# A change to a kernel

A Trainium2 kernel in raw Bass. Each change is traced through the code before it is run; then its result is given, and at the end why.

## The inputs

From the reference program:

~~~python
D_MODEL = 1024
BATCH = 1
SEQ = 256
DEPTH = 2
CHUNK = 64
D_CONV = D_MODEL // 4
CONV_WIDTH = 31
SB_HEAD_DIM = 64
D_SB = D_MODEL // 2
N_SB_HEADS = D_SB // SB_HEAD_DIM
RET_HEAD_DIM = 64
D_RET = D_MODEL // 4
N_RET_HEADS = D_RET // RET_HEAD_DIM
D_MIX = D_CONV + D_SB + D_RET
D_IN_PROJ = 2 * D_CONV + 3 * D_SB + 4 * D_RET
D_FF = ((8 * D_MODEL // 3 + 127) // 128) * 128
Q_BLOCK = 128
ROPE_BASE = 10000.0
EPS = 1e-6
GRID_W = 64
CTX_LEN = 256
N_HEADS = 8
Q_LORA = 384
KV_LORA = 256
QK_NOPE = 64
QK_ROPE = 32
V_HEAD = 64
ATTN_SCALE = (QK_NOPE + QK_ROPE) ** -0.5
HY_WIDTH = 512
HY_EMB = 17
HY_FILTER_HIDDEN = 64
HY_DECAY_MIN = -math.log(1e-2) / 1.5
HY_DECAY_MAX = -math.log(1e-2) / 0.3
D_FF_2 = 2816
N_EXPERTS = 8
TOP_K = 2
N_DENSE = (DEPTH + 1) // 2
N_MOE = DEPTH // 2
KV_START = Q_LORA
HY_START = KV_START + KV_LORA + QK_ROPE
GATE_START = HY_START + 3 * HY_WIDTH
IN_COLS = GATE_START + 2 * D_MODEL
_drawn_inputs = setup_inputs
def setup_inputs(seed=0):
    out = dict(first_inputs(seed))
    for name, value in second_inputs(seed + 1).items():
        if name != "x":
            out[name + "_2"] = value
    return out
def setup_inputs(seed=0):
    import zlib
    import numpy as np
    out = dict(_drawn_inputs(seed))
    spreads = {}
    factors = {'ffn1_norm': 2.791,
     'conv_ln_g': 4.416,
     'conv_ln_b': 5.982,
     'ret_norm_g': 5.092,
     'ffn2_norm': 4.08,
     'ctx_2': 3.856,
     'norm1_g_2': 3.638,
     'norm2_g_2': 4.852,
     'q_norm_g_2': 8.0,
     'kv_norm_g_2': 8.0,
     'w_uk_2': 2.801,
     'hy_short_b_2': 4.221,
     'hy_b1_2': 8.0,
     'hy_b2_2': 5.566,
     'hy_freq_2': 8.0,
     'hy_decay_2': 4.145,
     'final_g_2': 2.843}
    for name, (base, spread) in spreads.items():
        noise = np.random.default_rng([zlib.crc32(name.encode()), seed]).standard_normal(out[name].shape)
        drawn = base * np.exp(spread * noise) if base else spread * noise
        out[name] = __import__('jax').numpy.asarray(drawn.astype(out[name].dtype))
    for name, factor in factors.items():
        out[name] = (out[name] * factor).astype(out[name].dtype)
    return out
~~~

## The kernel

This version passes the check below. Parts that the changes do not touch are left out, as marked.

~~~python
from contextlib import ExitStack
import math
import concourse.bass as bass
from concourse import mybir
import numpy as np
F32 = mybir.dt.float32
F32R = mybir.dt.float32r
ALU = mybir.AluOpType
ACT = mybir.ActivationFunctionType
AX = mybir.AxisListType
T = 256
D = 1024
# ... lines 13 to 24 left out
SPLIT = 6
# ... lines 26 to 69 left out
    def next(self, k):
        self.seen[k] += 1
        return self.base[k] + self.seen[k]
# ... lines 73 to 88 left out
def program(nc, A, out):
    with ExitStack() as ctx:
        def sb(name, shape, dt=F32):
            return ctx.enter_context(nc.sbuf_tensor(name, shape, dt))
        def sem(name):
            return ctx.enter_context(nc.semaphore(name))
# ... lines 95 to 98 left out
        S = nc.alloc_sbuf_tensor_at("scratch", [128, 2 * SPLIT * 1024], F32, offset=split_at)
# ... lines 100 to 136 left out
        rows = S[:, 0:640].rearrange("p (a b) -> p a b", b=128)
# ... lines 138 to 147 left out
        earlier = sb("earlier", [128, NE, NE])
        small = sb("small", [128, 64])
        epsc, onec, zeroc, halfc = (small[:, 40 + i:41 + i] for i in range(4))
        def m(a, n):
            return M[:, a * 256:(a + n) * 256].rearrange("p (n t) -> p n t", t=T)
        CA, CB = m(0, 2), m(2, 2)
        QK1 = m(4, 8)
        V1 = M[:, 12 * 256:16 * 256].rearrange("p (a n) -> p a n", a=2)
        QKR = m(16, 4)
        VR = M[:, 20 * 256:22 * 256].rearrange("p (a n) -> p a n", a=2)
        GR = m(22, 2)
        rcos = M[:, 24 * 256:25 * 256]
        rsin = M[:, 25 * 256:26 * 256]
        DR = M[:, 26 * 256:32 * 256].rearrange("p (h n) -> p h n", h=4)
        VP = M[:, 32 * 256:32 * 256 + 2 * 288].rearrange("p (i n) -> p i n", i=2)
        CY = m(36, 2)
        U = m(0, 12)
# ... lines 165 to 170 stand in the diff
                                  "dve_to_act", "dve_rows", "act_done", "dve_done", "dve_to_pool", "act_to_pool")}
        dve_rows = hs["dve_rows"]
        pe_to_act, pe_to_dve, act_to_pe, act_to_dve, dve_to_pe, dve_to_act, act_done, dve_done = (
            hs[n] for n in ("pe_to_act", "pe_to_dve", "act_to_pe", "act_to_dve", "dve_to_pe", "dve_to_act",
                            "act_done", "dve_done"))
        dve_to_pool, act_to_pool = hs["dve_to_pool"], hs["act_to_pool"]
        landed = [sem(f"landed{s}") for s in range(RAW)]
        weight_high = sem("weight_high")
        weight_split = sem("weight_split")
        weight_used = sem("weight_used")
        consts_in = sem("consts_in")
# ... lines 182 to 187 stand in the diff
            return (w[0:kt * 128, n0:n0 + n].rearrange("(k p) n -> p k n", p=128), kt, n)
        def ffn_units(wg, wu, u0, wd, riders=None):
            us = []
            for kind, f in (FFN if riders is None else FFN_MOD):
                if kind == "mod":
                    at = riders[1] + f // 4 * 512
                    us.append((riders[0][f % 4 * 256:(f % 4 + 1) * 256, at:at + 512].rearrange("(k p) n -> p k n", p=128),
                               2, 512))
                elif kind == "down":
                    us.append((wd[f * 128:(f + 1) * 128, :].rearrange("p (k n) -> p k n", k=KT), KT, 128))
                else:
                    us.append(cols(wg if kind == "gate" else wu, (u0 if kind == "up" else 0) + f * 128, 128))
            return us
        def item_units(wg, wu, wd):
            us = []
            for kind, g, j in ITEM:
                n = GROUPS[g]
# ... lines 205 to 217 left out
        def in2_units(l, full):
            w = A["w_in_2"][l]
            at = ([0, 128, 256] if full else []) + KV_UNITS + ([HY0 + 128 * i for i in range(12)] if full else [])
            return [cols(w, a, 128) for a in at]
        def qkv_units(l, full):
            us = [cols(A["w_uq_2"][l], h * 96, 96, 3) for h in range(8)] if full else []
            us += [cols(A["w_uk_2"][l], j * 128, 128, 2) for j in range(4)]
            return us + [cols(A["w_uv_2"][l], j * 128, 128, 2) for j in range(4)]
        def merge_units(l):
            us = []
            for n in range(KT):
                us += [cols(A["w_in_2"][l], GATE0 + n * 128, 128), cols(A["w_in_2"][l], GATE0 + D + n * 128, 128),
                       cols(A["w_br_attn_2"][l], n * 128, 128, 4), cols(A["w_br_hy_2"][l], n * 128, 128, 4)]
# ... lines 231 to 250 left out
        MIXES = (("c0", 0, True), ("x0", 0, True), ("c1", 1, False), ("x1", 1, True))
        places2, sizes2 = {}, {}
        at = Place(2 * one.u, [2 * y for y in one.land])
        for inst, l, full in MIXES:
            phases = [("ffx", FFU), ("ffc", FFU)] if inst == "c1" else []
            phases += [(inst + "in", 18 if full else 3), (inst + "qkv", 16 if full else 8)]
            phases += [(inst + "merge", 32), (inst + "out", KT)] if full else []
# ... lines 258 to 275 left out
        for l in range(2):
            at = 0
            for k in ("ffn1_norm", "mix_norm", "ffn2_norm", "conv_b", "conv_ln_g", "conv_ln_b", "ret_norm_g"):
                at = row(l, at, vec(A[k][l]))
            at = row(l, at, A["conv_w"][l].rearrange("w (a b) -> (w a) b", b=128))
            assert at == 94
            row(2, 48 * l, vec(A["b_mod_2"][l]))
        at = 0
        for k in ("norm1_g_2", "norm2_g_2", "q_norm_g_2", "kv_norm_g_2", "hy_short_b_2", "hy_bias_2"):
            for l in range(2):
                at = row(3, at, vec(A[k][l]))
        for k in (A["final_norm"], A["final_g_2"], A["c_2"][0], A["c_ctx_2"]):
# ... lines 288 to 290 left out
        for l in range(2):
            at = row(4, at, A["hy_short_w_2"][l].rearrange("w (a b) -> (w a) b", b=128))
# ... lines 293 to 296 left out
        def _(sp):
# ... lines 298 to 306 left out
            sp.dma_start(ident[:, :], A["k_ident"]).then_inc(vectors_in, 16)
            for i, name in enumerate(("x", "ctx_2")):
                sp.dma_start(S[:, TOKENS + i * 2048:TOKENS + (i + 1) * 2048].rearrange("p (a d) -> p a d", a=2),
                             A[name][0].rearrange("(a p) d -> p a d", p=128)).then_inc(vectors_in, 16)
            for dst, src in vectors[:HALF_V]:
                sp.dma_start(dst, src).then_inc(vectors_in, 16)
            with sp.Fori(0, 2) as l:
                p = places1(l)
                w1, w2 = lay(A["ffn1_w_in"], l), lay(A["ffn1_w_out"], l)
                wm = lay(A["w_mod_2"], l)
                stream(ffn_units(w1, w1, FF, w2, (wm, 0)), p["ffn1"], FF1)
                w1, w2 = lay(A["mix_w_in"], l), lay(A["mix_w_out"], l)
                stream([cols(w1, n * 128, 128) for n in range(IN1)], p["in"], FF1)
                stream([cols(w2, n * 128, 128) for n in range(KT)], p["out"], IN1)
                w1, w2 = lay(A["ffn2_w_in"], l), lay(A["ffn2_w_out"], l)
                stream(ffn_units(w1, w1, FF, w2, (wm, MODH * 128)), p["ffn2"], KT)
            before = FF1
            def phase(name, units):
                nonlocal before
# ... lines 326 to 328 left out
            for inst, l, full in MIXES:
                if inst == "c1":
                    for nm in ("ffx", "ffc"):
                        phase(nm, ffn_units(A["ffn_w_gate_2"][0], A["ffn_w_up_2"][0], 0, A["ffn_w_down_2"][0]))
                phase(inst + "in", in2_units(l, full))
                phase(inst + "qkv", qkv_units(l, full))
                if full:
                    phase(inst + "merge", merge_units(l))
                    phase(inst + "out", [cols(A["w_out_2"][l], n * 128, 128) for n in range(KT)])
            sp.wait_ge(weight_split, OFF + moe_at.u)
            sp.wait_ge(plan_ready, 1)
            with sp.Fori(0, sp.value_load(plan[0:1, 32:33], min_val=1, max_val=ITEMS)) as i:
                e = sp.value_load(plan[0:1, bass.ds(i + 16, 1)], min_val=0, max_val=NE - 1)
                wg, wu, wd = (lay(A[k].rearrange("o e k n -> (o e) k n"), e)
                              for k in ("moe_w_gate_2", "moe_w_up_2", "moe_w_down_2"))
                stream(item_units(wg, wu, wd), place_moe(i), FFU)
        NT = 10
        @block.gpsimd
        def _(pool):
            heard = Heard("pool", hs)
            def const(dst, src):
                pool.dma_start(dst, src).then_inc(consts_in, 16)
            for dst, name in CONSTS:
                const(dst, A[name])
            const(rt[:, :, :], A["moe_router_2"][0].rearrange("(k p) e -> p k e", p=128))
# ... lines 354 to 359 stand in the diff
                                      (12032, 2, A["k_negt"]),
                                      (10370, 1, A["hy_freq_2"][l].rearrange("(a b) -> a b", b=1)),
# ... lines 362 to 367 stand in the diff
            pool.wait_ge(stored, 32)
        def bank(h):
            return W[:, h, :] if h < 4 else ACC[:, 2 * (h - 4):2 * (h - 4) + 2, :].rearrange("p a t -> p (a t)")
        SZ, SE, SN, SW = (S[:, i * 3072:(i + 1) * 3072].rearrange("p (h n) -> p h n", h=8) for i in range(4))
        fc, fsn, fs0 = (S[:, i * 512:(i + 1) * 512].rearrange("p (a f) -> p a f", a=2) for i in range(3))
        fcn = S[:, 1536:1792].rearrange("p (a f) -> p a f", a=2)
        ginv = S[:, 1792:2816].rearrange("p (f t) -> p f t", f=4)
        KF = S[:, 2816:5376].rearrange("p (f n) -> p f n", f=5)
        HH = S[:, 5888:7936].rearrange("p (a s n) -> p a s n", a=2, s=2)
        DECAY = S[:, 7936:8960]
        HSUM = S[:, 7936:8960].rearrange("p (a n) -> p a n", a=2)
        w3 = S[0:64, 8960:9984]
        ENV = S[:, 9984:12032].rearrange("p (a s n) -> p a s n", a=2, s=2)
        w1s, w2s, zs = S[0:17, 9984:10048], S[0:64, 10048:10112], S[0:17, 10112:10368]
        fq, b1c, b2c = (S[0:64, c:c + 1] for c in (10370, 10371, 10372))
        negt = S[:, 12032:12034]
        u_s, k_s, s_s = (S[0:64, c:c + 256] for c in (5888, 6144, 6400))
        ZT = S[:, 9984:11008].rearrange("p (a n) -> p a n", a=2)
        YF = S[:, 7936:9984].rearrange("p (f n) -> p f n", f=4)
        TMP = S[:, 11008:12032].rearrange("p (a n) -> p a n", a=2)
        P2 = S[:, 2816:3840].rearrange("p (a n) -> p a n", a=2)
        PT2 = S[:, 3840:4864].rearrange("p (a n) -> p a n", a=2)
        ROT = S[:, 4864:5376].rearrange("p (a t) -> p a t", a=2)
# ... lines 391 to 402 left out
        def _(pe):
# ... lines 404 to 473 left out
            def stick_scores(q, k):
                for h in range(8):
                    b, qh, kh = bank(h), q(h), k(h)
# ... lines 477 to 484 left out
            def mix1(p):
# ... lines 486 to 494 left out
                for h in range(8):
                    b = bank(h)
# ... lines 497 to 501 left out
                values(8, V1, SW, bank)
                pe.wait_ge(act_to_pe, heard.next("act_to_pe"))
                for h in range(4):
                    q, k = QKR[side(h), h // 2, :], QKR[side(h), 2 + h // 2, :]
                    f32(bank(h)[:, 0:256], k[:, 0:128], q)
                    last = f32(bank(h)[:, 256:384], k[:, 128:256], q[:, 128:256])
                last.then_inc(pe_to_dve, 1)
                pe.wait_ge(dve_to_pe, heard.next("dve_to_pe"))
                values(4, VR, SE, lambda h: bank(4 + h))
# ... lines 511 to 524 left out
            def attention(KN):
                nk = KN // 128
                for i in range(16 + 2):
                    if i < 16:
                        h, j = i // 2, i % 2
                        f32(W[:, i % 2, 0:KN], TT[0:96, h, j * 128:(j + 1) * 128], KTt[:, h, 0:KN]
                            ).then_inc(pe_to_dve, 1)
                    if 1 <= i <= 16:
                        pe.wait_ge(dve_to_pe, heard.next("dve_to_pe"))
                        for a in range(nk):
                            last = nc.tensor.transpose(W[:, 2 + (i - 1) % 2, a * 128:(a + 1) * 128],
                                                       P2[:, (i - 1) % 2, a * 128:(a + 1) * 128], ident[:, :])
                        last.then_inc(pe_to_act, 1)
                    if i >= 2:
                        pe.wait_ge(act_to_pe, heard.next("act_to_pe"))
                        h = (i - 2) // 2
                        for a in range(nk):
                            last = f32(ACC[0:64, 2 * (i % 2), 0:128], V2[:, a, h * 64:(h + 1) * 64],
# ... lines 543 to 552 stand in the diff
                pe.wait_ge(act_to_pe, heard.next("act_to_pe"))
                for a in range(2):
                    for c in range(2):
                        last = f32(W[:, 2 * a + c, :], s_s[:, a * 128:(a + 1) * 128], w3[:, c * 512:(c + 1) * 512])
                last.then_inc(pe_to_dve, 1)
                pe.wait_ge(act_to_pe, heard.next("act_to_pe"))
                for c in range(4):
                    for n in range(4):
                        last = f32(W[:, 0, c:c + 1], ENV[:, n // 2, n % 2, c * 128:(c + 1) * 128], ones[:, 0:1],
                                   n == 0, n == 3)
                last.then_inc(pe_to_dve, 1)
                pe.wait_ge(dve_to_pe, heard.next("dve_to_pe"))
                for f in range(5):
                    table = (fc, fc, fs0, fs0, fcn)[f]
                    o = W[:, 1, :] if f == 4 else bank(4 + f)
# ... lines 568 to 573 stand in the diff
                                                   ident[:, :])
                last.then_inc(pe_to_act, 1)
                pe.wait_ge(act_to_pe, heard.next("act_to_pe"))
                for f in range(4):
                    for a in range(2):
                        last = f32(bank(4 + f), (fc, fsn)[f // 2][:, a, f % 2 * 128:f % 2 * 128 + 128], ZT[:, a, :],
                                   a == 0, a == 1)
                last.then_inc(pe_to_dve, 1)
                pe.wait_ge(dve_to_pe, heard.next("dve_to_pe"))
                for c in range(4):
                    for f in range(4):
                        last = f32(W[:, c, 0:T], YF[:, f, c * 128:(c + 1) * 128], ginv[:, f, :], f == 0, f == 3)
                last.then_inc(pe_to_dve, 1)
            def mix2(inst, full):
                x = inst[0] == "x"
                norm()
                linear(places2[inst + "in"], IN2(full), lambda n: (Hhi, Hlo), to_in2(full), by_tile=True)
                for i in range(2 if x else 1):
                    last = f32(W[0:96, 1 + i, 0:T], selk[:, i, :], PQ[:, 5, :])
                last.then_inc(pe_to_dve, 1)
                for kt in ([3] if full else []) + [2]:
                    norm(kt)
                for _ in range(5 if full else 2):
                    pe.wait_ge(dve_to_pe, heard.next("dve_to_pe"))
                linear(places2[inst + "qkv"], QKV(full),
                       lambda n: (Ghi, Glo) if full and n < 8 else (Ghi[:, 3:5, :], Glo[:, 3:5, :]),
                       lambda n: "act", token_major=tuple(range(12 if full else 4, 16 if full else 8)))
                if not full:
                    return
                if x:
                    for h in range(8):
                        last = f32(W[0:96, h // 2, h % 2 * T:h % 2 * T + T], perm96[:, :], TT[0:96, h, :])
# ... lines 606 to 612 stand in the diff
                pe.wait_ge(dve_to_pe, heard.next("dve_to_pe"))
                linear(places2[inst + "out"], [(KT, 128)] * KT, lambda n: (Hhi, Hlo), lambda n: "act")
            def gather(tok):
                for k in range(KT):
                    for a in range(2):
                        last = mm(GP[:, k, :], tok[:, a, k * 128:(k + 1) * 128], sel[:, a, :], start=a == 0, stop=a == 1,
                                  skip_group_check=True)
                last.then_inc(pe_to_act, 1)
            def scatter(r):
                for d in range(4):
                    for y in (Yhi, Ylo):
                        at = (4 * r + d) * 128
                        last = mm(ACC[:, 4 + d, :], y[:, at:at + 128], selT[:, :], start=y is Yhi, stop=y is Ylo,
                                  skip_group_check=True)
                last.then_inc(pe_to_dve, 1)
            def turn(g):
                pe.wait_ge(dve_to_pe, heard.next("dve_to_pe"))
# ... lines 630 to 685 left out
            for k in range(KT):
                for a in range(2):
                    src = TOKENS + a * D + k * 128
                    last = nc.tensor.transpose(ACC[:, k, a * 128:(a + 1) * 128], S[:, src:src + 128], ident[:, :])
# ... lines 690 to 694 left out
            for k in range(KT):
                for a in range(2):
                    src = TOKENS + 2048 + a * D + k * 128
                    last = nc.tensor.transpose(W[:, k // 2, k % 2 * T + a * 128:k % 2 * T + a * 128 + 128],
                                               S[:, src:src + 128], ident[:, :])
# ... lines 700 to 713 left out
            for inst, l, full in MIXES:
                if inst == "c1":
# ... lines 716 to 718 left out
                mix2(inst, full)
# ... lines 720 to 777 left out
        def _(act):
# ... lines 779 to 783 left out
            def tell(name):
                A_(small[0:1, 50:51], small[0:1, 51:52], ACT.Copy)
                act.drain().then_inc(hs[name], 1)
            def split_units(p, units):
                def one_unit(n, size):
# ... lines 789 to 791 left out
                    A_(whi[:, sl, 0:w], raw[:, s, 0:w], ACT.Copy).then_inc(weight_high, 1)
# ... lines 793 to 815 left out
            def hidden(p, order):
                N = len(order)
                at = AT[N]
                def one_unit(n, w):
# ... lines 820 to 822 left out
                    A_(whi[:, sl, 0:w], raw[:, s, 0:w], ACT.Copy).then_inc(weight_high, 1)
                def high(f):
# ... lines 825 to 827 left out
                    A_(hhi[:, f % 2, 0:T], hd[:, f % 3, 0:T], ACT.Copy).then_inc(act_to_dve, 1)
# ... lines 829 to 842 left out
            def mix1(p):
                def evac(n, b):
                    if n < 2:
                        return A_(CA[:, n, :], b[:, 0:T], ACT.Copy)
                    if n < 4:
                        return A_(CB[:, n - 2, :], b[:, 0:T], ACT.Sigmoid)
                    if n < 12:
                        return A_(QK1[:, n - 4, :], b[:, 0:T], ACT.Copy)
                    if n < 16:
                        return A_(V1[:, :, (n - 12) * 128:(n - 11) * 128], b[:, 0:T].rearrange("p (a n) -> p a n", a=2), ACT.Copy)
                    if n < 20:
                        return A_(QKR[:, n - 16, :], b[:, 0:T], ACT.Copy)
                    if n < 22:
                        return A_(VR[:, :, (n - 20) * 128:(n - 19) * 128], b[:, 0:T].rearrange("p (a n) -> p a n", a=2), ACT.Copy)
# ... lines 857 to 866 left out
                for h in range(8):
                    A_(SZ[:, h, :], bank(h)[:, 0:384], ACT.Copy, scale=0.125)
# ... lines 869 to 877 left out
                for h in range(8):
                    A_(TT[h % 2 * 64:h % 2 * 64 + 64, 2 + h // 2, :], bank(h)[0:64, 0:T], ACT.Copy)
                tell("act_to_pe")
                act.wait_ge(pe_to_act, heard.next("pe_to_act"))
                for h in range(4):
                    A_(TT[h % 2 * 64:h % 2 * 64 + 64, 6 + h // 2, :], bank(4 + h)[0:64, 0:T], ACT.Copy)
# ... lines 884 to 897 left out
                act.wait_ge(act_done, heard.next("act_done"))
                split_x(TT, 0, Hhi, 0, 8)
                out_and_square(p["out"], X)
            def out_and_square(p, res):
                def evac(n, b):
                    act.wait_ge(dve_to_act, heard.next("dve_to_act"))
                    return A_(TT[:, n, :], res[:, n, :], ACT.Square)
                linear(p, [(KT, 128)] * KT, lambda n: "act", evac)
            def split_x(src, a, dst, b, n):
                A_(dst[:, b:b + n, :], src[:, a:a + n, :], ACT.Copy).then_inc(act_to_dve, 1)
            def attention(KN):
                for i in range(17):
                    if i < 16:
                        act.wait_ge(dve_to_act, heard.next("dve_to_act"))
                        c = i % 2 * 4
                        A_(P2[:, i % 2, 0:KN], W[:, i % 2, 0:KN], ACT.Exp, bias=small[:, c:c + 1], scale=SCALE,
                           accum_out=small[:, c + 1:c + 2]).then_inc(act_to_dve, 1)
# ... lines 915 to 921 stand in the diff
                act.wait_ge(dve_to_act, heard.next("dve_to_act"))
                link(A_(DECAY, DECAY, ACT.Abs))
                for a in range(2):
                    A_(ENV[:, a, :, :].rearrange("p s n -> p (s n)"), DECAY, ACT.Exp, scale=negt[:, a:a + 1])
# ... lines 926 to 936 stand in the diff
                t0 = T if x else 0
                norm(X if x else C, shift=lambda k: MOD[:, l, k, st:st + 1], dst=Hhi)
                def evac_in(n, b):
                    return A_(PQ[:, n if full else n + 3, :], b[:, 0:T], ACT.Copy)
                linear(places2[inst + "in"], IN2(full), to_in2(full), evac_in)
                tell("act_done")
                act.wait_ge(act_done, heard.next("act_done"))
                if full:
                    norm(PQ, 3, dst=Ghi, after="self")
                norm(PQ[:, 3:5, :], 2, dst=Ghi, at=3, after="one" if full else "self")
                def evac_qkv(n, b):
                    if full and n < 8:
                        return A_(TT[0:96, n, :], b[0:96, 0:T], ACT.Copy)
                    n -= 8 if full else 0
                    if n < 4:
                        A_(KTt[0:64, 2 * n, t0:t0 + T], b[0:64, 0:T], ACT.Copy)
                        return A_(KTt[0:64, 2 * n + 1, t0:t0 + T], b[64:128, 0:T], ACT.Copy)
                    n -= 4
                    return A_(V2[:, t0 // 128:t0 // 128 + 2, n * 128:(n + 1) * 128],
                              b[:, 0:T].rearrange("p (a n) -> p a n", a=2), ACT.Copy)
                linear(places2[inst + "qkv"], QKV(full), lambda n: "act", evac_qkv)
# ... lines 958 to 964 stand in the diff
                def evac_merge(n, b):
                    j, w = n // 4, n % 4
                    return A_(PQ[:, (4, 2)[j % 2] + w, :], b[:, 0:T], ACT.Sigmoid)
                p = places2[inst + "merge"]
                upto = split_units(p, [a * b for a, b in MERGE])
                upto(LEAD)
                for n in range(len(MERGE)):
                    upto(n + 1 + LEAD)
                    if to_merge(n) == "act":
                        act.wait_ge(weight_used, OFF + p.u + n + 1)
                        evac_merge(n, W[:, n % 4, :]).then_inc(act_to_pe, 1)
                        if n % 4 == 1:
                            tell("act_to_dve")
                act.wait_ge(dve_to_act, heard.next("dve_to_act"))
                split_x(TT, 0, Hhi, 0, 8)
                out_and_square(places2[inst + "out"], X if x else C)
                if not x:
                    tell("act_done")
                    act.wait_ge(act_done, heard.next("act_done"))
            def split_rows():
                act.wait_ge(dve_to_act, heard.next("dve_to_act"))
                A_(Yhi[:, :], Y, ACT.Copy).then_inc(act_to_dve, 1)
            def item(p):
                at = {x: n for n, x in enumerate(ITEM)}
                def one_unit(n, w):
# ... lines 990 to 992 left out
                    A_(whi[:, sl, 0:w], raw[:, s, 0:w], ACT.Copy).then_inc(weight_high, 1)
                def high(g):
                    act.wait_ge(pe_to_act, heard.next("pe_to_act"))
                    A_(hgi[:, g % 2, 0:GROUPS[g]], W[:, 2 * (g % 2), 0:GROUPS[g]], ACT.Copy).then_inc(act_to_dve, 1)
# ... lines 997 to 999 left out
                for g in range(NG):
# ... lines 1001 to 1006 left out
                    if g == 3:
                        upto(n + SPLIT + 1)
                        act.wait_ge(pe_to_act, heard.next("pe_to_act"))
                        A_(now[:, 4:5], ACC[:, 6, 0:1], ACT.Copy)
                        A_(selT[:, :], ACC[:, 4, :], ACT.Copy)
# ... lines 1012 to 1015 left out
                A_(Hhi[:, :, 0:128], GP, ACT.Copy).then_inc(act_to_pe, 1)
# ... lines 1017 to 1019 left out
                A_(Hlo[:, :, 0:128], GP, ACT.Copy).then_inc(act_to_pe, 1)
# ... lines 1021 to 1023 left out
            for b in range(4):
                A_(X[:, 2 * b:2 * b + 2, :], ACC[:, 2 * b:2 * b + 2, :], ACT.Copy)
# ... lines 1026 to 1028 left out
            A_(CS4[:, :, 0:2], CS[:, :, :], ACT.Copy).then_inc(act_to_dve, 1)
            act.wait_ge(pe_to_act, heard.next("pe_to_act"))
            for b in range(4):
                A_(C[:, 2 * b:2 * b + 2, :], W[:, b, :].rearrange("p (k t) -> p k t", k=2), ACT.Copy)
# ... lines 1033 to 1046 left out
            for inst, l, full in MIXES:
                if inst == "c1":
# ... lines 1049 to 1052 left out
                mix2(inst, full, l)
# ... lines 1054 to 1056 left out
            for o, dst in ((W, TOKhi), (ACC, TOKlo)):
                act.wait_ge(pe_to_act, heard.next("pe_to_act"))
                for b in range(4):
                    A_(dst[:, b // 2, b % 2 * 512:b % 2 * 512 + 512],
                       W[:, b, :] if o is W else ACC[:, 2 * b:2 * b + 2, :].rearrange("p k t -> p (k t)"), ACT.Copy)
            tell("act_to_pe")
            for dst in (Hhi, Hlo):
                act.wait_ge(pe_to_act, heard.next("pe_to_act"))
                A_(dst[:, :, 0:128], GP, ACT.Copy).then_inc(act_to_pe, 1)
# ... lines 1066 to 1073 left out
            for a in range(2):
                act.wait_ge(pe_to_act, heard.next("pe_to_act"))
                for b in range(2):
                    A_(S[:, a * 1024 + b * 512:a * 1024 + b * 512 + 512], W[:, 2 * a + b, :], ACT.Copy)
                tell("act_to_pool")
        @block.vector
        def _(dve):
# ... lines 1081 to 1085 left out
            def tell(name):
                V.memset(small[0:1, 48:49], 0.0)
                dve.drain().then_inc(hs[name], 1)
            def settle():
                tell("dve_done")
                dve.wait_ge(dve_done, heard.next("dve_done"))
# ... lines 1092 to 1108 left out
            def norm(src, gain, kt=KT, shift=None, hi=None, lo=None, at=0, to=None, told=False):
# ... lines 1110 to 1124 left out
                if hi is None:
                    settle()
# ... lines 1127 to 1177 left out
            def mix1(p):
# ... lines 1179 to 1182 left out
                def conv(n):
# ... lines 1184 to 1186 left out
                    if n >= 4:
                        for j, i in taps[4 * (n - 4):4 * (n - 3)]:
# ... lines 1189 to 1193 left out
                            if i == 1:
                                settle()
# ... lines 1196 to 1206 left out
                for h in range(8):
                    V.tensor_tensor(SW[:, h, :], SZ[:, h, :], bank(h)[:, 0:384], ALU.subtract)
# ... lines 1209 to 1212 left out
                for h in range(4):
                    V.tensor_tensor(SE[:, h, :], bank(h)[:, 0:384], DR[:, h, :], ALU.mult)
# ... lines 1215 to 1225 left out
                settle()
# ... lines 1227 to 1240 left out
                        V.tensor_scalar(small[:, c:c + 1], small[:, c + 2:c + 3], -SCALE, None, ALU.mult
                                        ).then_inc(dve_to_act, 1)
                    if i >= 2:
                        dve.wait_ge(pe_to_dve, heard.next("pe_to_dve"))
                        h, j = (i - 2) // 2, i % 2
                        V.tensor_copy(OA[h % 2 * 64:h % 2 * 64 + 64, h // 2, j * 128:(j + 1) * 128],
                                      ACC[0:64, 2 * (i % 2), 0:128])
                    if i < 16:
                        dve.wait_ge(act_to_dve, heard.next("act_to_dve"))
                        link(V.reciprocal(small[:, c + 3:c + 4], small[:, c + 1:c + 2]))
                        V.tensor_scalar(P2[:, i % 2, 0:KN], P2[:, i % 2, 0:KN], small[:, c + 3:c + 4], None, ALU.mult
                                        ).then_inc(dve_to_pe, 1)
            tables = 0
            def sine_argument(b, o):
                link(V.tensor_scalar(u_s, o, b, fq, ALU.add, ALU.mult))
                link(V.tensor_scalar(k_s, u_s, 1.0 / (2 * math.pi), ROUND, ALU.mult, ALU.add))
                link(V.tensor_scalar(k_s, k_s, ROUND, None, ALU.subtract))
# ... lines 1258 to 1268 stand in the diff
                sine_argument(b2c, W[0:64, 1, 0:T])
                dve.wait_ge(pe_to_dve, heard.next("pe_to_dve"))
                tell("dve_to_act")
                dve.wait_ge(act_to_dve, heard.next("act_to_dve"))
                for a in range(2):
                    for s in range(2):
                        V.tensor_tensor(HH[:, a, s, :], W[:, 2 * a + s, :], ENV[:, a, s, :], ALU.mult)
                settle()
                link(V.memset(HH[0:1, 0, 1, :], 0.0))
                tell("dve_to_act")
                dve.wait_ge(pe_to_dve, heard.next("pe_to_dve"))
                V.reciprocal(rn, W[:, 0, 0:4])
# ... lines 1281 to 1286 stand in the diff
                    kr, ki, ka = KF[:, f, :], KF[:, 2 + f, :], KF[:, 4 if f == 0 else 1, :]
                    V.tensor_tensor(YF[:, f, :], zr, kr, ALU.mult)
                    V.tensor_tensor(TMP[:, 0, :], zi, ki, ALU.mult)
                    V.tensor_tensor(YF[:, 2 + f, :], zr, ki, ALU.mult)
                    V.tensor_tensor(TMP[:, 1, :], zi, ka, ALU.mult)
                    settle()
                    V.tensor_tensor(YF[:, f, :], YF[:, f, :], TMP[:, 0, :], ALU.subtract)
                    V.tensor_tensor(YF[:, 2 + f, :], YF[:, 2 + f, :], TMP[:, 1, :], ALU.add)
                    settle()
                tell("dve_to_pe")
                for c in range(4):
                    bias = PV[:, 3, 66 + 4 * l + c:67 + 4 * l + c]
                    V.tensor_scalar(U[:, c, :], U[:, c, :], bias, None, ALU.mult)
                settle()
                dve.wait_ge(pe_to_dve, heard.next("pe_to_dve"))
                for c in range(4):
                    V.scalar_tensor_tensor(U[:, 4 + c, :], W[:, c, 0:T], rn[:, c:c + 1], U[:, c, :], ALU.mult, ALU.add)
                settle()
                V.tensor_tensor(U[:, 4:8, :], U[:, 4:8, :], U[:, 8:12, :], ALU.mult)
                settle()
            def mix2(inst, full, l):
                x = inst[0] == "x"
# ... lines 1309 to 1320 left out
                linear(places2[inst + "in"], IN2(full), to_in2(full), evac_in)
                settle()
# ... lines 1323 to 1327 left out
                    link(V.tensor_tensor(ROT[64:96, 1, :], W[64:96, 2, 0:T], msin[64:96, :], ALU.mult))
                    link(V.tensor_tensor(ROT[64:96, 0, :], ROT[64:96, 0, :], ROT[64:96, 1, :], ALU.add))
                else:
                    link(V.tensor_copy(ROT[64:96, 0, :], W[64:96, 1, 0:T]))
                V.tensor_copy(KTt[64:96, :, t0:t0 + T], ROT[64:96, 0, :].unsqueeze(1).broadcast_to([32, 8, T]))
                if full:
                    norm(PQ, lambda k: PV[:, 3, 32 + 3 * l + k:33 + 3 * l + k], 3, hi=Ghi, lo=Glo, told=True)
                norm(PQ[:, 3:5, :], lambda k: PV[:, 3, 38 + 2 * l + k:39 + 2 * l + k], 2, hi=Ghi, lo=Glo, at=3, told=not full)
                linear(places2[inst + "qkv"], QKV(full), lambda n: "act", None)
                if not full:
                    return
                dve.wait_ge(weight_used, OFF + places2[inst + "qkv"].u + sizes2[inst + "qkv"])
                tell("dve_to_pool")
                if x:
                    dve.wait_ge(pe_to_dve, heard.next("pe_to_dve"))
                    for h in range(8):
                        rotate(TT[0:96, h, :], TT[0:96, h, :], W[0:96, h // 2, h % 2 * T:h % 2 * T + T], mcos[:, :],
# ... lines 1345 to 1351 stand in the diff
                def evac_merge(n, b):
                    j = n // 4
                    if n % 4 == 2:
                        dve.wait_ge(act_to_dve, heard.next("act_to_dve"))
                        V.tensor_tensor(TT[:, j, :], PQ[:, (4, 2)[j % 2], :], b[:, 0:T], ALU.mult
                                        ).then_inc(dve_to_pe, 1)
                    else:
                        V.tensor_tensor(PQ[:, j % 2, :], PQ[:, (4, 2)[j % 2] + 1, :], b[:, 0:T], ALU.mult
                                        ).then_inc(dve_to_pe, 1)
                        settle()
                        V.tensor_tensor(TT[:, j, :], TT[:, j, :], PQ[:, j % 2, :], ALU.add)
                linear(places2[inst + "merge"], MERGE, to_merge, evac_merge)
                tell("dve_to_act")
                split_lo(TT, 0, Hhi, Hlo, 0, 8).then_inc(dve_to_pe, 1)
                def evac_out(n, b):
                    V.scalar_tensor_tensor(res[:, n, :], b[:, 0:T], MOD[:, l, 16 + n, st:st + 1], res[:, n, :],
                                           ALU.mult, ALU.add).then_inc(dve_to_act, 1)
                linear(places2[inst + "out"], [(KT, 128)] * KT, lambda n: "dve", evac_out)
# ... lines 1370 to 1431 left out
            settle()
            dve.wait_ge(act_to_dve, heard.next("act_to_dve"))
            V.tensor_tensor(CS4[:, :, 2:4], CS[:, :, :], CS4[:, :, 0:2].bitcast(F32), ALU.subtract)
            settle()
            with dve.Fori(0, 2) as l:
# ... lines 1437 to 1448 left out
                settle()
# ... lines 1450 to 1455 left out
            settle()
            norm(X, lambda k: PV[:, 3, 74 + k:75 + k], to=X)
            for inst, l, full in MIXES:
                if inst == "c1":
                    for name, st, res in (("ffx", 0, X), ("ffc", 1, C)):
# ... lines 1461 to 1463 left out
                        settle()
                mix2(inst, full, l)
# ... lines 1466 to 1479 left out
            settle()
# ... lines 1481 to 1503 left out
            settle()
# ... lines 1505 to 1523 left out
            with dve.Fori(0, n_items) as i:
                heard.enter("items", i)
                item(place_moe(i), i)
                settle()
# ... lines 1528 to 1533 left out
            settle()
            norm(X, lambda k: PV[:, 3, 82 + k:83 + k])
            tell("dve_to_pe")
def tables():
# ... lines 1538 to 1586 left out
    got = dict(k_plan=plan, k_ident=ident, k_tri=tri, k_blk=blk, k_perm64=perm64, k_perm96=perm96, k_selk=selk, k_mask=mask,
               k_mcos=mcos, k_msin=msin, k_ret=ret, k_decay=decay.reshape(128, -1), k_dft=dft, k_hyz=hyz,
               k_negt=-tl.reshape(2, 128).T, k_earlier=earlier)
    return {k: np.ascontiguousarray(v, dtype=f) for k, v in got.items()}
def kernel(**inputs):
# ... lines 1592 to 1594 left out
    arrays, A = {}, {}
    for name, a in [*inputs.items(), *tables().items()]:
        a = np.ascontiguousarray(a)
        arrays[f"in_{name}"] = a
        A[name] = nc.dram_tensor(f"in_{name}", a.shape, mybir.dt.from_np(a.dtype), kind="ExternalInput").ap()
    out = nc.dram_tensor("out_0", (1, T, D), F32, kind="ExternalOutput").ap()
    nc.disable_value_cache = True
    program(nc, A, out)
    r = run_bass_kernel_spmd(nc, [arrays], core_ids=[0])
    return r.results[0]["out_0"]
~~~

## The check

Each version is built for the chip and then run in the instruction-level simulator with its race detector on. The run must end, and the outputs must be finite and agree with the reference within bounds. A version can fail by a data race, a semaphore race, a deadlock, NaN or inf, wrong values, a read of memory that it has not written, or a refusal by the build. The simulator fills memory that was never written with NaN and refuses most reads of bytes that still belong to an earlier tile.

## Change 1, to the kernel above

~~~diff
--- before.py
+++ after.py
@@ -165,6 +165,7 @@
         PQ = m(12, 6)
         KTt = M[0:96, 18 * 256:34 * 256].rearrange("p (h n) -> p h n", h=8)
         V2 = M[:, 34 * 256:42 * 256].rearrange("p (a n) -> p a n", a=4)
+        kept = nc.dram_tensor("kept", (128, 5 * 512), F32).ap()
         ACC = ctx.enter_context(nc.psum_tensor("ACC", [128, KT, T], F32))
         W = ctx.enter_context(nc.psum_tensor("W", [128, 4, 512], F32))
         hs = {n: sem(n) for n in ("pe_to_act", "pe_to_dve", "act_to_pe", "act_to_dve", "dve_to_pe",
@@ -182,6 +183,8 @@
         vectors_in = sem("vectors_in")
         table_in = sem("table_in")
         stored = sem("stored")
+        kept_in = sem("kept_in")
+        kept_out = sem("kept_out")
         plan_ready = sem("plan_ready")
         block = ctx.enter_context(nc.Block())
         def cols(w, n0, n, kt=KT):
@@ -354,6 +357,12 @@
             for inst, l, full in MIXES:
                 if full:
                     pool.wait_ge(dve_to_pool, heard.next("dve_to_pool"))
+                    if inst == "x0":
+                        pool.dma_start(S[:, 0:2816], A["k_dft"]).then_inc(table_in, 16)
+                        pool.wait_ge(dve_to_pool, heard.next("dve_to_pool"))
+                        pool.wait_ge(kept_out, 16)
+                        pool.dma_start(S[:, 2816:5376], kept).then_inc(kept_in, 16)
+                        continue
                     for a, n, src in ((0, 2816, A["k_dft"]), (8960, 1024, A["hy_w3_2"][l]),
                                       (7936, 1024, A["hy_decay_2"][l].rearrange("a b -> (a b)").partition_broadcast(128)),
                                       (9984, 64, A["hy_w1_2"][l]), (10048, 64, A["hy_w2_2"][l]), (10112, 256, A["k_hyz"]),
@@ -362,6 +371,9 @@
                                       (10371, 1, A["hy_b1_2"][l].rearrange("(a b) -> a b", b=1)),
                                       (10372, 1, A["hy_b2_2"][l].rearrange("(a b) -> a b", b=1))):
                         pool.dma_start(S[0:src.shape[0], a:a + n], src).then_inc(table_in, 16)
+                    if inst == "c0":
+                        pool.wait_ge(act_to_pool, heard.next("act_to_pool"))
+                        pool.dma_start(kept, S[:, 2816:5376]).then_inc(kept_out, 16)
             for a in range(2):
                 pool.wait_ge(act_to_pool, heard.next("act_to_pool"))
                 pool.dma_start(out[0, a * 128:(a + 1) * 128, :], S[:, a * 1024:(a + 1) * 1024]).then_inc(stored, 16)
@@ -543,10 +555,7 @@
                                        PT2[:, i % 2, a * 128:(a + 1) * 128], a == 0, a == nk - 1)
                         last.then_inc(pe_to_dve, 1)
             tables = 0
-            def hyena():
-                nonlocal tables
-                tables += NT
-                pe.wait_ge(table_in, 16 * tables)
+            def hyena_filter():
                 f32(W[0:64, 0, 0:T], w1s, zs).then_inc(pe_to_dve, 1)
                 pe.wait_ge(act_to_pe, heard.next("act_to_pe"))
                 f32(W[0:64, 1, 0:T], w2s, s_s).then_inc(pe_to_dve, 1)
@@ -568,6 +577,14 @@
                     for a in range(2):
                         last = f32(o, table[:, a, f % 2 * 128:f % 2 * 128 + 128],
                                    HSUM[:, a, :] if f in (0, 1, 4) else HH[:, a, 0, :], a == 0, a == 1)
+            def hyena(again):
+                nonlocal tables
+                tables += 1 if again else NT
+                pe.wait_ge(table_in, 16 * tables)
+                if again:
+                    pe.wait_ge(dve_to_pe, heard.next("dve_to_pe"))
+                else:
+                    hyena_filter()
                 for i in range(4):
                     for a in range(2):
                         last = nc.tensor.transpose(W[:, 2 + a, i * 128:(i + 1) * 128], U[:, i, a * 128:(a + 1) * 128],
@@ -606,7 +623,7 @@
                     last.then_inc(pe_to_dve, 1)
                     pe.wait_ge(dve_to_pe, heard.next("dve_to_pe"))
                 attention(512 if x else 256)
-                hyena()
+                hyena(inst == "x0")
                 pe.wait_ge(dve_to_pe, heard.next("dve_to_pe"))
                 linear(places2[inst + "merge"], MERGE,
                        lambda n: ((Hhi, Hlo), (Hhi, Hlo), (Ghi, Glo), (Ghi[:, 4:8, :], Glo[:, 4:8, :]))[n % 4], to_merge)
@@ -915,7 +932,7 @@
                     if i >= 1:
                         act.wait_ge(pe_to_act, heard.next("pe_to_act"))
                         A_(PT2[:, (i - 1) % 2, 0:KN], W[:, 2 + (i - 1) % 2, 0:KN], ACT.Copy).then_inc(act_to_pe, 1)
-            def hyena():
+            def hyena_filter():
                 for _ in range(2):
                     act.wait_ge(dve_to_act, heard.next("dve_to_act"))
                     A_(s_s, u_s, ACT.Sin).then_inc(act_to_pe, 1)
@@ -926,11 +943,18 @@
                 tell("act_to_dve")
                 act.wait_ge(dve_to_act, heard.next("dve_to_act"))
                 A_(ENV[:, :, :, :], HH[:, :, :, :], ACT.Abs).then_inc(act_to_pe, 1)
+            def hyena(inst):
+                if inst != "x0":
+                    hyena_filter()
                 act.wait_ge(pe_to_act, heard.next("pe_to_act"))
-                for f in range(5):
-                    A_(KF[:, f, :], W[:, 1, :] if f == 4 else bank(4 + f), ACT.Copy)
+                if inst != "x0":
+                    for f in range(5):
+                        A_(KF[:, f, :], W[:, 1, :] if f == 4 else bank(4 + f), ACT.Copy)
                 A_(ZT[:, :, :], W[:, 2:4, :], ACT.Copy)
                 tell("act_to_pe")
+                if inst == "c0":
+                    tell("act_to_pool")
+                    act.wait_ge(kept_out, 16)
             def mix2(inst, full, l):
                 x = inst[0] == "x"
                 st = 0 if x else 1
@@ -958,7 +982,7 @@
                 if not full:
                     return
                 attention(512 if x else 256)
-                hyena()
+                hyena(inst)
                 act.wait_ge(dve_to_act, heard.next("dve_to_act"))
                 split_x(PQ, 0, Ghi, 0, 4)
                 split_x(U, 4, Ghi, 4, 4)
@@ -1258,11 +1282,7 @@
                 link(V.scalar_tensor_tensor(u_s, k_s, -TWO_PI_HI, u_s, ALU.mult, ALU.add))
                 link(V.scalar_tensor_tensor(u_s, k_s, -TWO_PI_LO, u_s, ALU.mult, ALU.add))
                 V.tensor_scalar(u_s, u_s, PI_BELOW, -PI_BELOW, ALU.min, ALU.max).then_inc(dve_to_act, 1)
-            def hyena(l):
-                nonlocal tables
-                settle()
-                tables += NT
-                dve.wait_ge(table_in, 16 * tables)
+            def hyena_filter():
                 dve.wait_ge(pe_to_dve, heard.next("pe_to_dve"))
                 sine_argument(b1c, W[0:64, 0, 0:T])
                 dve.wait_ge(pe_to_dve, heard.next("pe_to_dve"))
@@ -1281,6 +1301,18 @@
                 V.tensor_tensor(HSUM[:, :, :], HH[:, :, 0, :], HH[:, :, 1, :], ALU.add)
                 settle()
                 V.tensor_tensor(HH[:, :, 0, :], HH[:, :, 0, :], HH[:, :, 1, :], ALU.subtract).then_inc(dve_to_pe, 1)
+            def hyena(l, again):
+                nonlocal tables
+                settle()
+                if again:
+                    tell("dve_to_pool")
+                    tell("dve_to_pe")
+                tables += 1 if again else NT
+                if again:
+                    dve.wait_ge(kept_in, 16)
+                else:
+                    dve.wait_ge(table_in, 16 * tables)
+                    hyena_filter()
                 dve.wait_ge(pe_to_dve, heard.next("pe_to_dve"))
                 for f in range(2):
                     zr, zi = bank(4 + f), bank(6 + f)
@@ -1345,7 +1377,7 @@
                                msin[:, :], (S[0:96, 2816 + 512 * h:3072 + 512 * h], S[0:96, 3072 + 512 * h:3328 + 512 * h]))
                     tell("dve_to_pe")
                 attention(512 if x else 256, PQ)
-                hyena(l)
+                hyena(l, inst == "x0")
                 tell("dve_to_act")
                 split_lo(PQ, 0, Ghi, Glo, 0, 4)
                 split_lo(U, 4, Ghi, Glo, 4, 4).then_inc(dve_to_pe, 1)
~~~

### Trace

1. The hunks in order.
 - New DRAM tensor `kept`, (128, 2560) fp32.
 - New semaphores `kept_in` and `kept_out`.
 - Pool, x0: only the `k_dft` DMA, then a second wait on `dve_to_pool`, `kept_out` 16, and a DMA `kept` to S[:, 2816:5376].
 - Pool, c0: after ten DMAs, a wait on `act_to_pool` and a DMA of S[:, 2816:5376] to `kept`.
 - PE: `hyena` is split; x0 skips the filter, counts one table and takes one `dve_to_pe`.
 - ACT: split; x0 skips the filter and the KF copies; c0 tells Pool and waits for `kept_out`.
 - DVE: split; x0 tells Pool and PE, waits for `kept_in`, skips the filter.
 - Three call sites pass the new argument.

2. Is the filter of c0 the one x0 needs? MIXES gives c0 and x0 both l = 0, and the filter inputs (`hy_w1_2[l]`, `hy_w2_2[l]`, `hy_w3_2[l]`, `hy_decay_2[l]`, `hy_freq_2[l]`, `hy_b1_2[l]`, `hy_b2_2[l]`, `k_hyz`, `k_negt`, `k_dft`) hold only l and constants. Both use T = 256. KF is thus the same for both, and x1 (l = 1) recomputes. KF is five slabs of 512, columns 2816 to 5376, and `kept` is 5 * 512 wide, so every byte read back was written.

3. `table_in`. c0 issues 10 DMAs: 160. x0 issues 1: 176. x1 issues 10: 336. PE counts 10, 11, 21 and waits for 160, 176, 336. DVE counts the same, waits 160, none, 336. No value can be filled by a later DMA: x1's DMAs follow the fourth `dve_to_pool`, which follows PE's wait for 176 through PE's later `pe_to_dve`.

4. `dve_to_pool`. DVE increments: c0 1, x0 after qkv 2, x0 in `hyena` 3, x1 4. Pool's `next` calls: 1, 2, 3, 4; c1 is not full and is skipped. Increments 2 and 3 may both arrive before Pool looks, but one engine raises them in order and each wait wants a minimum, so wait 2 still implies the qkv point. `act_to_pool`: c0 gives 1, the output loop 2 and 3; Pool listens in that order.

5. Handshakes removed with the filter in x0. PE to DVE: four increments (W0, W1, the four-bank product, the sums) against four DVE waits. DVE to ACT: two sines and two tells against two plus one plus one ACT waits. ACT to PE: two Sin and one Abs against three PE waits. ACT to DVE: one tell, one wait. DVE to PE: the HH subtract against one PE wait; x0 replaces this with `tell("dve_to_pe")` and the wait in the `again` branch. All balance.

6. Deadlock in c0? ACT tells PE first, then Pool, then waits for `kept_out`. Pool has issued its ten DMAs and waits only on `act_to_pool` = 1. The copy needs nothing from ACT after that. ACT resumes. In x0, DVE tells Pool and PE before waiting on `kept_in`; Pool's other condition, `kept_out`, was met in c0. PE's products after the transposes need ACT's ZT copy, which needs only the transposes' `pe_to_act`. No cycle.

7. Is the outgoing copy complete data, and kept from being overwritten? The KF copies precede a `drain` carrying the increment, and the Trainium skill's PSUM page says a drain waits for the engine to go fully idle. So the DMA reads finished KF. The next writers of 2816:5376 are ROT, `rotate` scratch and P2 in x0. ACT's P2 is after its own wait. DVE's writes come after merge, where DVE waits on `act_to_dve` from ACT, which lies after the `kept_out` wait. DVE's c0 writes, YF 7936:9984 and TMP 11008:12032, miss the region.

8. Can the incoming copy land on live attention data? Region 2816:5376 is P2, PT2 and ROT. DVE's last attention trip, i = 17, waits for PE's product, the last reader of PT2. P2's last reader, the transpose of trip 16, is earlier on PE; MATMULs complete in program order by that same page. DVE then settles and tells Pool. ACT's PT2 writes precede PE's reads. Ordered. DVE then waits for the full 16, which the skill's DMA page says means all data landed, before reading KF. PE and ACT do not touch KF in x0.

9. The early `k_dft` DMA into 0:2816 runs during attention. Rotation scratch covers 2816 to 6912; nothing printed in attention touches 0:2816. PE waits for 176. The c0 readers of `ginv` finished before DVE's c0 final multiplies, hence before tell 2.

10. PSUM in x0. Transposes write W[:, 2] and W[:, 3]; ACT's last read of these, trip 16, signalled PE through `act_to_pe`. ACC banks, read by DVE in trip 17, are covered by the new `dve_to_pe`. W banks 0 and 1 are written only in the inverse product, after another `dve_to_pe`. No collision.

11. ACT's x0 ZT goes to 9984:11008. ENV and the small tables are not loaded in x0; ZT's c0 reader, PE, had finished. U[:, 0:4] is settled before the tell, so the transposes read final values.

12. What else does the filter leave behind? `rn`, from `V.reciprocal(rn, W[:, 0, 0:4])`, used in `U[:, 4 + c, :]`. It is not saved and must survive c0's merge through x0's attention. Printed writers of `small` are columns 0 to 7, 48 and 50; `rn`'s own definition is in left-out lines, so its survival cannot be closed here. No printed line overwrites a name `rn`.

13. Legality. The DMAs are fp32 to fp32, SBUF to DRAM and back, on Pool, with 128 partitions and contiguous rows. No operand is new for a compute engine. Names: `last` is assigned by the transposes before its use; `l` is not used in the filters; `tables` is nonlocal where changed.

14. Weighing. No printed line yields a race, hang or unwritten read. The riskiest new access is the reload of KF over P2 and PT2, closed by `tell("dve_to_pool")` after `settle()` and by `dve.wait_ge(kept_in, 16)`. The residue is `rn`, whose loss would give wrong values. The forecast is a pass.

Verdict before the run: it passes the check (chance of passing: 80 in 100).

### Result

The version passed the check.

## Why change 1 passed

A near version failed with a semaphore race:

~~~text
SemaphoreRace: Pool (I-4209) increments semaphore 127:table_in from 176 to 192 and is not ordered after PE (I-13050)'s wait for it >= 176, which can be met by Pool (I-4206) (incremented it to 176) and also by this update: on hardware the wait may pass after either.
~~~

From that version to this one:

~~~diff
--- before.py
+++ after.py
@@ -184,4 +184,5 @@
         table_in = sem("table_in")
         stored = sem("stored")
+        kept_in = sem("kept_in")
         kept_out = sem("kept_out")
         plan_ready = sem("plan_ready")
@@ -361,5 +362,5 @@
                         pool.wait_ge(dve_to_pool, heard.next("dve_to_pool"))
                         pool.wait_ge(kept_out, 16)
-                        pool.dma_start(S[:, 2816:5376], kept).then_inc(table_in, 16)
+                        pool.dma_start(S[:, 2816:5376], kept).then_inc(kept_in, 16)
                         continue
                     for a, n, src in ((0, 2816, A["k_dft"]), (8960, 1024, A["hy_w3_2"][l]),
@@ -582,5 +583,4 @@
                 pe.wait_ge(table_in, 16 * tables)
                 if again:
-                    tables += 1
                     pe.wait_ge(dve_to_pe, heard.next("dve_to_pe"))
                 else:
@@ -1308,7 +1308,9 @@
                     tell("dve_to_pool")
                     tell("dve_to_pe")
-                tables += 2 if again else NT
-                dve.wait_ge(table_in, 16 * tables)
-                if not again:
+                tables += 1 if again else NT
+                if again:
+                    dve.wait_ge(kept_in, 16)
+                else:
+                    dve.wait_ge(table_in, 16 * tables)
                     hyena_filter()
                 dve.wait_ge(pe_to_dve, heard.next("pe_to_dve"))
~~~

The risky place is the pair of x0 DMAs on Pool. The first loads `k_dft` and takes `table_in` from 160 to 176; the second brings `kept` back.

In the near version both carried `table_in`. The second DMA waits only on `dve_to_pool` and `kept_out`. DVE's `tell("dve_to_pool")` is not ordered after PE's table wait, so nothing ordered the second increment after it. The message names exactly this: Pool I-4209 goes from 176 to 192, while PE I-13050 waits for 176, which I-4206 or I-4209 can meet. The Trainium skill's DMA page gives the chip's reason: engines finish independently, so two in-flight DMAs sharing a semaphore can satisfy a count before the first has landed. PE could then read `fc` early (not run on a chip).

Here `.then_inc(kept_in, 16)` takes the reload off that count. Only `k_dft` can raise `table_in` to 176, and only the reload raises `kept_in`, which DVE waits for before reading KF. PE and DVE each count one table. The next `table_in` increments, x1's ten, follow the fourth `dve_to_pool`, reached by DVE only after PE's `pe_to_dve` that comes after its 176 wait.

The deciding rule behind the message: an increment that a `>=` wait does not count, but that could help to meet it in place of one that it counts, must be ordered after that wait or after the increments that it counts.

The trace in hindsight. Step 3 decided it: it recounted 160, 176, 336 and tied x1's increments to PE's wait through `pe_to_dve`. Step 8 closed the other side, the reload over P2 and PT2 and DVE's wait for the full 16. The removed handshakes in step 5 recount to four, four, three, one and one, as stated. Step 7's list of next writers is likely short: `S` has `2 * SPLIT * 1024` columns at `offset=split_at`, and DVE waits on `weight_used` before the tables are loaded there, so the split weights of c0's merge probably overwrite KF before x0 does (the definition of `whi` is left out). The ordering still holds, since ACT's merge splits come after its `kept_out` wait. Step 12 rested on left-out lines for `rn`; the pass settles that its values serve x0 in this run. Step 8 also leans on DVE's attention loop, whose header is not printed; the pass fits trip 17 as its last.

To carry over. When a change adds a second DMA that may be in flight beside one already counted on a semaphore, check whether the later increment is ordered after every wait on the earlier count, or after the increments that make up that count; if it is ordered after neither, a separate semaphore is one way to keep the count unambiguous.
